# A change to a kernel

A Trainium2 kernel in raw Bass. Each change is traced through the code before it is run; then its result is given, and at the end why.

## The inputs

From the reference program:

~~~python
D_MODEL = 1024
BATCH = 1
SEQ = 256
DEPTH = 2
CHUNK = 64
N_A_LAYERS = DEPTH // 2
N_B_LAYERS = DEPTH - N_A_LAYERS
MIX_WIDTH = D_MODEL
MEM_TOKENS = 256
MEM_HEADS = 4
MEM_WIDTH = D_MODEL // 4
MEM_HEAD_DIM = MEM_WIDTH // MEM_HEADS
A_WIDTH = MIX_WIDTH - MEM_WIDTH
A_HEADS = 4
A_HEAD_DIM = A_WIDTH // A_HEADS
A_CONV = 4
B_HEAD_DIM = 64
B_HEADS = A_WIDTH // B_HEAD_DIM
B_WIDTH = B_HEADS * B_HEAD_DIM
BAND_CHUNKS = 9
BAND = BAND_CHUNKS * CHUNK
KV_PAD = BAND - CHUNK
MAX_REL = 128
REL_SIZE = MAX_REL + CHUNK
D_FF = ((8 * D_MODEL // 3 + 127) // 128) * 128
FFN_CONV = 3
A_IN = 4 * A_WIDTH + 2 * A_HEADS + MEM_WIDTH
B_IN = B_WIDTH + MEM_WIDTH
EPS = 1e-6
GRID_W = 64
CTX_LEN = 256
NA_HEADS = 8
NA_HEAD_DIM = 64
NA_WIDTH = NA_HEADS * NA_HEAD_DIM
NA_KH = 8
NA_KW = 16
HG_HEADS = 4
HG_KEY_DIM = 128
HG_VAL_DIM = 128
HG_KEY = HG_HEADS * HG_KEY_DIM
HG_VAL = HG_HEADS * HG_VAL_DIM
HG_CHUNK = 32
D_FF_2 = 2816
CONV_W = 3
N_EVEN = (DEPTH + 1) // 2
N_ODD = DEPTH // 2
def setup_inputs(seed=0):
    out = dict(first_inputs(seed))
    for name, value in second_inputs(seed + 1).items():
        if name != "x":
            out[name + "_2"] = value
    return out
def setup_inputs(seed=0):
    import zlib
    import numpy as np
    out = dict(_drawn_inputs(seed))
    spreads = {}
    factors = {'a_conv_b': 6.293,
     'ffn_conv_b': 3.687,
     'norm_mix_w_2': 4.556,
     'norm_ffn_w_2': 5.873,
     'na_rpb_2': 8.0,
     'hg_lb_logits_2': 8.0,
     'hg_norm_w_2': 8.0,
     'od_conv_b_2': 64.0,
     'ffn_conv_b_2': 8.0,
     'final_norm_w_2': 8.228}
    for name, (base, spread) in spreads.items():
        noise = np.random.default_rng([zlib.crc32(name.encode()), seed]).standard_normal(out[name].shape)
        drawn = base * np.exp(spread * noise) if base else spread * noise
        out[name] = __import__('jax').numpy.asarray(drawn.astype(out[name].dtype))
    for name, factor in factors.items():
        out[name] = (out[name] * factor).astype(out[name].dtype)
    return out
~~~

## The kernel

This version passes the check below. Parts that the changes do not touch are left out, as marked.

~~~python
import concourse.bass as bass
from concourse import mybir
from contextlib import ExitStack
FP = mybir.dt.float32
FR = mybir.dt.float32r
U32 = mybir.dt.uint32
ACT = mybir.ActivationFunctionType
ALU = mybir.AluOpType
AXX = mybir.AxisListType.X
P = 128
D = 1024
KB = D // P
T = 256
EPS = 1e-6
FF = 2816
NI = FF // 256
RING = 4
SLOTS = 3
TURN = 4
NEG = -1e30
MH, MD = 4, 192
BH = 12
HGH = 4
CH = 32
# ... lines 25 to 29 left out
def beside(order, prefix):
    out = []
    for n, name in enumerate(order):
# ... lines 33 to 36 left out
        elif name not in ("b_out0", "b_out1", "-") and name not in order[:n]:
            kind = "tm" if name[:-1] in ("kv_v", "a_v") else "fm"
            out.append((name, 1, kind, "lat2" if name.startswith("b_q") else "lat"))
            if name == "b_q2":
                out.append(("b_out0", 1, "fm", "mix"))
    return out
STREAM = [
    ("mk0", 1, "fm", "ctx"), ("mv0", 1, "tm", "ctx"),
    ("a_qm", 1, "fm", "lat"), *beside(A_BESIDE, None), ("a_qk", 4, "fm", "lat"), ("a_o", 3, "fm", "lat"),
    ("ada_a", 6, "ada", None), ("mk1", 1, "fm", "ctx"), ("ada_a", 2, "ada", None), ("mv1", 1, "tm", "ctx"), ("a_out", 4, "fm", "mix"), ("ffn0", 3 * NI, "ffn", "lat"),
    ("kv_k0", 1, "fm", "lat"), ("b_qm", 1, "fm", "lat2"), *beside(B_BESIDE, "ada_b"),
# ... lines 48 to 57 stand in the diff
    ("o_cu", 8, "fm", "lat"), ("o_out", 4, "fm", "mix"),
    ("ffn3", 2, "ffn", "lat"), ("ada_f3", 4, "ada", None), ("ffn3", 3 * NI - 2, "ffn", "lat"),
]
class Job:
    def __init__(self, unit, kind, half, src, number, banked, filled):
        self.unit, self.kind, self.half, self.src = unit, kind, half, src
        self.number, self.banked, self.filled = number, banked, filled
def plan():
    jobs, unit, number, banked, last, ada, seen, split = {}, 0, 0, 0, [], {}, 0, [0]
    for name, units, kind, src in STREAM:
        out = jobs.get(name, [])
        if kind == "ada":
            ada[name] = seen
# ... lines 71 to 82 stand in the diff
JOBS, NU, LAST, ADA, SPLIT = plan()
JOBS["e_nv0"], JOBS["e_nv1"] = JOBS["e_nv"][:3], JOBS["e_nv"][3:]
# ... lines 85 to 91 stand in the diff
    return LAST[DENSE[SPLIT[v] - SLOTS]] if SPLIT[v] >= SLOTS else 0
def weight_slot(v):
    return SPLIT[v] % SLOTS
def ahead(v):
# ... lines 96 to 102 stand in the diff
    for n, name in enumerate(order):
        if name == "ada":
            out[n] = ("ada", f"{prefix}{order[:n].count(name)}")
        elif name in ("b_out0", "b_out1"):
# ... lines 107 to 113 left out
VECS = {}
# ... lines 115 to 121 left out
CONS = {}
# ... lines 123 to 127 left out
HCONS = {"m_f": (0, T), "m_b": (T, T), "scan_f": (512, 512), "scan_b": (1024, 512)}
def build(nc, io, out):
    JN = JOBS
    with ExitStack() as ctx:
        def sb(name, shape, dt=FP):
            return ctx.enter_context(nc.sbuf_tensor(name, shape, dt))
        def sem(name):
            return ctx.enter_context(nc.semaphore(name))
        raw = [sb(f"raw{i}", [P, 2048]) for i in range(RING)]
        whi = [sb(f"whi{i}", [P, 2048], FR) for i in range(SLOTS)]
        wlo = [sb(f"wlo{i}", [P, 2048], FR) for i in range(SLOTS)]
        x = sb("x", [P, KB, T])
        t = sb("t", [P, KB, T])
        h_all = sb("h_all", [P, KB, 4 * T], FR)
        h_hi = h_all[:, :, T:3 * T]
        h_lo = h_all[:].rearrange("p k (a b) -> p k a b", b=T)[:, :, 0::3, :]
        mix_hi = sb("mix_hi", [P, KB, T], FR)
# ... lines 145 to 150 stand in the diff
        gw = sb("gw", [P, KB, 8])
        lb = sb("lb", [P, 4, 2, HGH])
        rs = sb("rs", [P, T])
        var = sb("var", [P, T])
        sc = sb("sc", [P, KB, 14])
        rs_col = sb("rs_col", [P, 2])
# ... lines 157 to 159 left out
        mod = sb("mod", [P, 2, 48, 2])
# ... lines 161 to 220 left out
        band = area(7168, BH, 384)
# ... lines 222 to 240 left out
        nbias = area(10752, 48, 64)
# ... lines 242 to 248 left out
        def vc(name, c=0, n=1):
            at = VECS[name][0] + c
            return vec[:, at:at + n]
        def cn(name):
            if name in HCONS:
                return idle(*HCONS[name])
            at, w = CONS[name]
            return con[:, at:at + w]
        def psum(name):
            return ctx.enter_context(nc.psum_tensor(name, [P, 512], FP))
        L = [psum("L0"), psum("L1")]
        Dn = [psum(f"D{i}") for i in range(4)]
        M0 = psum("M0")
# ... lines 262 to 265 left out
        m_cols = M0[:, 0:192].rearrange("p (a b) -> p a b", b=2)
        def tile(h, qb, q, k, w, v, mix, bufs, bias=None, needs=None):
# ... lines 268 to 270 left out
        def rpb_and_zeros(n):
            at = arena[:, 10752 + 64 * n:10752 + 64 * n + T]
# ... lines 273 to 289 left out
        shared = JOBS["e_nv1"][0].banked % 2
        T_N[0]["needs"], T_N[3 - shared]["needs"], T_N[2 + shared]["needs"] = "e_nq", "e_nv0", "e_nv1"
        FB = {0: [L[0], L[1], Dn[2], Dn[3]], 1: [N0, Dn[1], L[0], L[1]], 2: [L[0], L[1], N0, L[0]]}
        def ffn_bank(i, r):
# ... lines 294 to 300 stand in the diff
        raw_used = [sem(f"raw_used{i}") for i in range(RING)]
        unit_hi = sem("unit_hi")
        job_done, job_evac = sem("job_done"), sem("job_evac")
        out_done = sem("out_done")
        dve_step, act_step = sem("dve_step"), sem("act_step")
        R = {n: sem(n) for n in (
            "ones_set", "sc_clear", "cc_ready", "rows_clear", "ada_out", "ada_turned", "ctx_hi", "ctx_lo", "piece_hi", "piece_lo", "sq_done", "ss_done", "rv_done", "rs_done", "t_done",
            "h_hi_done", "h_lo_done", "rs_turn", "ctx_t", "sg_done", "v1_done", "rs1_done", "x_ready", "mod_ready", "q_silu", "o_sig",
            "gate_parts", "gate_copy", "gate_T", "gate_in", "gate_e", "gate_l", "row_ready", "em_exp", "em_ready",
# ... lines 310 to 316 stand in the diff
        def pieces(h):
            b = 3 * (h // 2)
            return (b, b + 1, 0) if h % 2 == 0 else (b + 2, b + 1, 64)
        def evacuated(name):
# ... lines 321 to 324 left out
        def used(v):
            return raw_used[v % RING], v // RING + 1
        def finished(name):
            return JOBS[name][-1].number + 1
        block = ctx.enter_context(nc.Block())
        @block.sync
        def _(sp):
            for i in range(4):
                c = slice(512 * i, 512 * i + 512)
                sp.dma_start(raw[0][:, c], io["units"][0][:, c]).then_inc(ld_first[i] if i < 3 else raw_full[0], 16)
            sp.dma_start(x[:], io["x"]).then_inc(ld["x"], 16)
            sp.dma_start(raw[1][:], io["units"][1]).then_inc(raw_full[1], 16)
            sp.dma_start(vec[:], io["vecs"]).then_inc(ld["vec"], 16)
            sp.dma_start(raw[2][:], io["units"][2]).then_inc(raw_full[2], 16)
            sp.dma_start(gw[:], io["gate"]).then_inc(ld["gate"], 16)
            sp.dma_start(con[:], io["cons"]).then_inc(ld["con"], 16)
            sp.dma_start(raw[3][:], io["units"][3]).then_inc(raw_full[3], 16)
            whole = NU // RING
            with sp.Fori(1, whole) as g:
                for r in range(RING):
                    sp.wait_ge(raw_used[r], g)
                    sp.dma_start(raw[r][:], io["units"][bass.ds(RING * g + r, 1)].rearrange("a p n -> (a p) n")) \
                        .then_inc(raw_full[r], 16)
            for v in range(whole * RING, NU):
                sp.wait_ge(*used(v - RING))
                sp.dma_start(raw[v % RING][:], io["units"][v]).then_inc(raw_full[v % RING], 16)
# ... lines 351 to 356 left out
        def _(gp):
            nc.gpsimd.memset(ones[:], 1.0).then_inc(R["ones_set"], 1)
            nc.gpsimd.memset(sc[:], 0.0).then_inc(R["sc_clear"], 1)
            gp.wait_ge(ld["con"], 16)
            for h in range(MH):
                gp.wait_ge(R["ml_e"], h + 1)
                for c in (0, T):
                    nc.gpsimd.tensor_tensor(m_e[:, c:c + P], m_e[:, c:c + P], cn("causal"), ALU.mult) \
                        .then_inc(R["ml_mask"], 1)
            gp.wait_ge(R["ml_s"], MH)
            gp.dma_start(t[:], io["ctx"]).then_inc(ld["ctx"], 16)
            gp.wait_ge(R["rs_done"], 4)
# ... lines 369 to 374 stand in the diff
            gp.dma_start(nbias, io["nax"]).then_inc(ld["nbias"], 16)
            gp.wait_ge(R["mix_lo_done"], MIX["od"])
            gp.dma_start(final_rows, io["finw"]).then_inc(ld["finw"], 16)
        @block.scalar
        def _(act):
            A = nc.scalar
            made, stats, applied, copied = [0], [0], [0], [0]
            def hi(v):
                act.wait_ge(raw_full[v % RING], 16 * (v // RING + 1))
                if prior_job(v):
                    act.wait_ge(job_done, prior_job(v))
                A.activation(whi[weight_slot(v)][:], raw[v % RING][:], ACT.Copy).then_inc(unit_hi, 1)
            def rows_out():
                name, j = MODS[copied[0]]
                if copied[0] % 4 == 3:
                    act.wait_ge(*used(j.unit))
                    if copied[0] > 3:
                        act.wait_ge(R["ada_turned"], copied[0] // 4)
# ... lines 393 to 399 left out
            def jobs(name, after=None):
                for n, j in enumerate(JOBS[name]):
                    upto(ahead(j.unit))
                    if after:
                        if LAST[j.unit] == j.number + 1:
                            upto(ahead(j.unit) + 1)
                        act.wait_ge(job_evac, j.banked + 1)
                        after(n, j)
# ... lines 408 to 419 left out
            def apply(shift=None, col=0, before=None):
                base = KB * applied[0]
                applied[0] += 1
                if before:
                    act.wait_ge(job_done, before)
                for k in range(KB):
# ... lines 426 to 429 left out
                    else:
                        A.activation(dst, t[:, k, :], ACT.Identity, bias=shift(k)).then_inc(R["h_hi_done"], 1)
# ... lines 432 to 437 left out
            def attention(tl, t0, g0, banks, beside={}, after={}, extra={}):
                pairs = len(tl) // 2
                SB_, PT_, OB = banks
                for s in range(pairs + 3):
                    if s < pairs:
                        for i in (2 * s, 2 * s + 1):
# ... lines 444 to 447 left out
                            A.activation(a["p"][g % 4][:, 0:a["w"]], SB_[g % len(SB_)][:, 0:a["w"]], ACT.Exp,
                                         bias=small[g % 4][:, 0:1], scale=1.0 if a["bias"] is None else -1.0,
# ... lines 450 to 452 left out
                    for i in (2 * s, 2 * s + 1):
                        kind, j = beside.get(i, (None, None))
# ... lines 455 to 468 left out
                        kind, j = beside.get(i - 2, (None, None))
# ... lines 470 to 494 left out
            def ffn(name, f, func, token_rows=False):
# ... lines 496 to 510 left out
                def gate(i):
# ... lines 512 to 612 left out
            A.activation(g_row[0:4, 2, :], g_row[0:4, 2, :], ACT.Ln, bias=1.0).then_inc(R["gate_l"], 1)
# ... lines 614 to 626 left out
            for h in range(MH + 1):
# ... lines 628 to 635 left out
                if h:
                    _, _, pr = pieces(h - 1)
# ... lines 638 to 657 left out
            act.wait_ge(ld["ctx"], 16)
# ... lines 659 to 679 left out
            act.wait_ge(R["lb_in"], 1)
            A.activation(lb[:, 0:2], lb[:, 0:2], ACT.Exp).then_inc(R["lb_exp"], 1)
# ... lines 682 to 696 left out
            for i in range(4):
                act.wait_ge(R["x_ready"], 4 + i + 1)
                square(x, i)
                for c in (2 * i, 2 * i + 1):
                    A.activation(sg[:, c, :], x[:, c, :], ACT.Square, scale=vc("fin_g", c)).then_inc(R["sg_done"], 1)
# ... lines 702 to 710 left out
            def silu(a):
                A.activation(a, a, ACT.Silu).then_inc(R["hgq_silu"], 1)
            def of(name, half=0):
                act.wait_ge(job_evac, JOBS[name][half].banked + 1)
# ... lines 715 to 720 stand in the diff
                    upto(JOBS["e_nv0"][0].unit)
                if e < 2 * HGH:
                    act.wait_ge(R["hg_fg"], e + 1)
                    A.activation(s_b[s], s_fg[s], ACT.Ln).then_inc(R["hg_g"], 1)
                if 0 < e <= 2 * HGH:
                    act.wait_ge(R["hg_att"], e)
                    A.activation(s_kt.rearrange("p a b -> p (a b)"), Dn[1][:], ACT.Copy).then_inc(R["hg_kdt"], 1)
                    if e > 1:
                        rows_out()
                if e < 2 * HGH:
                    act.wait_ge(R["hg_b"], e + 1)
                    if e > 1:
                        act.wait_ge(R["hg_o"], e - 1)
                    A.activation(s_q[s], s_b[s][:, 0:T], ACT.Exp).then_inc(R["hg_e"], 1)
                    A.activation(s_k[s], s_b[s][:, 0:T], ACT.Exp, scale=-1.0).then_inc(R["hg_e"], 1)
                    ends = s_b[s][:, CH - 1:T:CH] if s == 0 else s_b[s][:, 0:T:CH]
                    A.activation(s_dec[s][:], ends, ACT.Exp).then_inc(R["hg_e"], 1)
                    act.wait_ge(R["hg_bd"], e + 1)
                    A.activation(s_bd[s], s_bd[s], ACT.Exp).then_inc(R["hg_e"], 1)
# ... lines 740 to 820 left out
            def row_square(n):
                act.wait_ge(R["x_ready"], 4 * 3 + n + 1)
                A.activation(xt_sq[n], xt[:, n // 2, 512 * (n % 2):512 * (n % 2) + 512], ACT.Square, scale=1.0 / 32.0,
                             accum_out=h_ss[:, n // 2, n % 2:n % 2 + 1]).then_inc(R["fin_sq"], 1)
            def row_root(tb):
                act.wait_ge(R["fin_rv"], tb + 1)
                A.activation(h_rs[:, tb, 0:1], h_rs[:, tb, 0:1], ACT.Sqrt).then_inc(R["fin_rs"], 1)
# ... lines 828 to 835 left out
        def _(dve):
            V = nc.vector
            steps, made, stats, applied, rounded = [0], [0], [0], [0], [0]
            def step(ins):
                ins.then_inc(dve_step, 1)
                steps[0] = steps[0] + 1
            def sync():
                dve.wait_ge(dve_step, steps[0])
# ... lines 844 to 855 left out
            def jobs(name, evac, after={}):
                for n, j in enumerate(JOBS[name]):
                    upto(ahead(j.unit))
                    dve.wait_ge(job_done, j.number + 1)
                    evac(n, j, bank(j)).then_inc(job_evac, 1)
                    if n in after:
                        after[n]()
# ... lines 863 to 930 left out
                                V.tensor_tensor_reduce(b, b, a["bias"], -1.0, 3e38, ALU.add, ALU.min,
                                                       small[g % 4][:, 0:1]).then_inc(R["at_max"], 1)
# ... lines 933 to 980 left out
            def ffn(name, f, offsets, gate=None, scaled=True, g=None, early=None, rows=None):
                u0 = JOBS[name][-1].unit - 3 * NI + 1
                d0 = SPLIT[JOBS[name][0].unit]
                at = VECS["ffn_conv"][0] + 8 * NI * f
# ... lines 985 to 989 left out
                def tap(i, n):
                    def col(c):
# ... lines 992 to 1119 left out
            def qk_conv(n, j, b):
                if n >= 2:
                    dve.wait_ge(R["q_silu"], n - 1)
                at = VECS["a_conv"][0] + 10 * n
# ... lines 1124 to 1132 left out
            def gate_rows():
                dve.wait_ge(R["gate_T"], 1)
                bias = vc("gate_b", 0, 2)[0:4].unsqueeze(2).to_broadcast([4, 2, T])
# ... lines 1136 to 1167 left out
            def output_gate(n):
                j = JOBS["a_o"][n]
                dve.wait_ge(job_done, j.number + 1)
# ... lines 1171 to 1183 left out
            def numerator(h):
                full, half, pr = pieces(h)
# ... lines 1186 to 1224 left out
            for h in range(MH):
                full, half, pr = pieces(h)
                hp = slice(pr, pr + 64)
                V.tensor_tensor(m_hm[:, full, :], ao[:, full, :], m_v[:, h, :], ALU.mult).then_inc(R["ml_h"], 1)
                V.tensor_tensor(m_hm[hp, half, :], ao[hp, half, :], m_v[hp, h, :], ALU.mult).then_inc(R["ml_h"], 1)
            for i in range(2):
                b3 = slice(3 * i, 3 * i + 3)
                dve.wait_ge(R["ml_h"], 4 * i + 4)
                dve.wait_ge(R["mix_hi_done"], MIX["memA"] + i + 1)
# ... lines 1234 to 1242 stand in the diff
                                                vc(name, at, KB), ALU.add, ALU.mult))
                sync()
                if fin is not None:
                    step(V.tensor_tensor(gain[:, fin, :], gain[:, fin, :], vc("fin_g", 0, KB), ALU.mult))
                    sync()
                V.tensor_copy(mod_mark[:], ones[:, 0:1]).then_inc(R["mod_ready"], 1)
                dve.wait_ge(R["mod_ready"], ready)
# ... lines 1250 to 1285 left out
            V.tensor_tensor(lb[:, 1], lg[:, 1], lb[:, 2], ALU.subtract).then_inc(R["lb_in"], 1)
            def ctx_rows(k):
                if k >= 2:
                    c = k - 2
                    dve.wait_ge(R["h_hi_done"], rounded[0] + c + 1)
                    V.scalar_tensor_tensor(h_lo[:, c, 1, :], ctx_t[c % 2], mod[:, 0, c, 1:2],
                                           h_hi[:, c, T:512].bitcast(FP), ALU.add, ALU.subtract).then_inc(R["h_lo_done"], 1)
                    dve.wait_ge(R["h_lo_done"], rounded[0] + c + 1)
                if k < KB:
                    dve.wait_ge(ld["ctx"], 32)
# ... lines 1296 to 1301 left out
            between[5] = lambda: dve.wait_ge(ld["band"], 16)
# ... lines 1303 to 1306 left out
            dve.wait_ge(R["lb_exp"], 1)
# ... lines 1308 to 1328 left out
            for n, j in enumerate(JOBS["e_ff0"]):
                dve.wait_ge(job_done, j.number + 1)
# ... lines 1331 to 1340 left out
            dve.wait_ge(ld["hcons"], 16)
            chunk_mask = [cn("m_f"), cn("m_b")]
            resets = [cn("scan_f"), cn("scan_b")]
            def values(h):
                if h == 2:
                    dve.wait_ge(job_evac, JOBS["e_hi1"][0].banked + 1)
                for tb in range(2):
                    for c in range(4):
                        V.tensor_scalar(s_vb[:, tb, c * P:c * P + P], hv[:, tb, h * P:h * P + P],
                                        cn("row4")[:, c:c + 1], None, ALU.mult).then_inc(R["hg_vb"], 1)
            def forget(e):
                h, d = e // 2, e % 2
                dve.wait_ge(R["hgf_sig"], 4 * (h // 2) + 2 * d + h % 2 + 1)
                V.tensor_scalar(s_fg[d], hf[d][:, h, :], lb[:, 3, d, h:h + 1], lb[:, 2, d, h:h + 1],
                                ALU.mult, ALU.add).then_inc(R["hg_fg"], 1)
            def mask(e):
                dve.wait_ge(R["hg_att"], e + 1)
# ... lines 1358 to 1361 left out
            def decays(e):
                d = e % 2
                dve.wait_ge(R["hg_g"], e + 1)
                order = (lambda ap: ap[:, ::-1]) if d else (lambda ap: ap)
                V.tensor_tensor_scan(order(s_b[d]), order(resets[d]), order(s_b[d]), 0.0, ALU.mult, ALU.add) \
                    .then_inc(R["hg_b"], 1)
                step(V.tensor_scalar(s_fg[d], s_fg[d], -1.0, 1.0, ALU.mult, ALU.add))
                dve.wait_ge(R["hg_b"], e + 1)
# ... lines 1370 to 1374 left out
                V.tensor_tensor(s_bd[d][:, T:512], cend.to_broadcast([P, T]), s_b[d][:, T:512], ALU.subtract) \
                    .then_inc(R["hg_bd"], 1)
# ... lines 1377 to 1391 left out
            def decayed(e):
                h, d = e // 2, e % 2
                dve.wait_ge(R["hgq_silu"], 1 if h < 2 else 3)
                dve.wait_ge(R["hg_e"], 4 * e + 4)
# ... lines 1396 to 1398 left out
                V.tensor_tensor(s_bd[d], s_bd[d], s_fg[d], ALU.mult).then_inc(R["hg_kd"], 1)
# ... lines 1400 to 1406 left out
            def store(j):
                dve.wait_ge(job_done, j.number + 1)
                b = bank(j)[:]
                V.tensor_copy(homes[j], b if j.kind == "fm2" else pair(b)).then_inc(job_evac, 1)
            def store_nq(n):
                j = JOBS["e_nq"][n]
                dve.wait_ge(job_done, j.number + 1)
                V.tensor_scalar(nq[:, 2 * n:2 * n + 2, :], pair(bank(j)[:]), 0.125, None, ALU.mult).then_inc(job_evac, 1)
            forget(0)
            decays(0)
            jobs("e_hi0", lambda n, j, b: V.tensor_copy(hv[:, 2 * n:2 * n + 2, 0:256], pair(b[:])), {0: lambda: decayed(0)})
# ... lines 1418 to 1423 stand in the diff
                    upto(JOBS["e_nq"][1].unit)
                if i == passes + 2:
                    upto(JOBS["e_nv0"][0].unit)
                    store_nq(0)
                if i < passes:
# ... lines 1429 to 1455 left out
                if 0 < i <= passes:
                    states(i - 1)
                if i < passes:
                    decayed(i)
                    upto(H_BESIDE[i][-1].unit)
                if i == passes:
# ... lines 1462 to 1473 stand in the diff
            step(V.memset(n_zero, 0.0))
            sync()
            dve.wait_ge(ld["nbias"], 16)
            attention(T_N, len(T_A) + len(T_B), 10, MIX["hg"], WIDE, BESIDE_N,
                      {JOBS["e_nv1"][0]: lambda b: store_nv(3, None, b)})
            residual("e_out", lambda k: mod[:, 0, 16 + k, 0:1])
# ... lines 1480 to 1484 left out
            jobs("o_b", lambda n, j, b: V.tensor_copy(ogb[:, 2 * n:2 * n + 2, :], pair(b[:])),
                 {2: lambda: modulation(1, 24, 40, 4, [(4, 32, 0, "ffn_w2", KB)])})
# ... lines 1487 to 1490 left out
            def short_conv(n):
                dve.wait_ge(job_evac, JOBS["o_cu"][2 * n + 1].banked + 1)
                at = VECS["od_conv"][0] + 8 * n
# ... lines 1494 to 1503 left out
            for n, j in enumerate(JOBS["o_cu"]):
                upto(j.unit + 2)
                dve.wait_ge(job_done, j.number + 1)
# ... lines 1507 to 1516 left out
            def row_update(n, done):
# ... lines 1518 to 1520 left out
                else:
                    dve.wait_ge(job_done, done)
                step(V.tensor_tensor(y_part[n % 2], Dn[n][:], gate_wide[:, c], ALU.mult))
                sync()
                V.tensor_tensor(xt[:, n // 2, c], xt[:, n // 2, c], y_part[n % 2], ALU.add).then_inc(R["x_ready"], 1)
            def row_moment(tb):
                dve.wait_ge(R["fin_sq"], 2 * tb + 2)
                step(V.scalar_tensor_tensor(h_rs[:, tb, 0:1], h_ss[:, tb, 0:1], EPS, h_ss[:, tb, 1:2], ALU.add, ALU.add))
                sync()
                V.reciprocal(h_rs[:, tb, 0:1], h_rs[:, tb, 0:1]).then_inc(R["fin_rv"], 1)
            def row_scale(n):
                c = slice(512 * (n % 2), 512 * (n % 2) + 512)
                dve.wait_ge(R["fin_rs"], n // 2 + 1)
                V.scalar_tensor_tensor(t_rows[:, n // 2, c], xt[:, n // 2, c], h_rs[:, n // 2, 0:1], final_rows[:, c],
                                       ALU.mult, ALU.mult).then_inc(R["t_done"], 1)
            def final_rows_out(done):
                dve.wait_ge(R["xt_copied"], 4)
                dve.wait_ge(R["gate_copied"], 2)
                dve.wait_ge(ld["finw"], 16)
# ... lines 1540 to 1549 left out
        def _(pe):
# ... lines 1551 to 1560 left out
            def job(j, first=False, h_base=None, mixed=None, parts=(0, 1), order=range(KB), mid=None, begin=True, end=True,
# ... lines 1562 to 1564 left out
                c0, cw = {"lat": (0, T), "lat2": (T, T), "mix": (0, T), "ctx": (T, T), "both": (0, 512)}[j.src]
                if 0 in parts and begin:
                    if ready is None:
                        pe.wait_ge(*used(j.unit))
# ... lines 1569 to 1572 left out
                def product(part, k, start, stop):
# ... lines 1574 to 1581 left out
                    else:
                        dst = b[:, part * 256:part * 256 + 256]
                        at = (c0 if j.kind == "tm" else j.half * T) + part * P
# ... lines 1585 to 1605 left out
            def jobs(name, fresh=False, after={}, mixed=None, order=range(KB), mid=None, begun={}):
                for n, j in enumerate(JOBS[name]):
                    rest = [k for k in order if k not in begun.get(n, ())]
                    job(j, n in begun or n == 0 and (fresh or mixed is not None), h_in[0] if fresh else None, mixed,
                        order=rest, mid=mid, begin=n not in begun)
                    if n == 0 and fresh:
                        h_in[0] += KB
                    if n in after:
                        after[n]()
            def turn(n):
                pe.wait_ge(R["ada_out"], n + 1)
                for c in range(2):
                    ins = mm(m_cols[:, 8 * n + c:8 * n + 8:2, :], ada_row[:, c * P:c * P + P], cn("fold"), start=True, stop=True)
                ins.then_inc(R["ada_turned"], 1)
            def modulate(n, first=False):
                v, u = MODS[n][1].unit, n % 4
                if u == 0 and not first:
                    turn(n // 4 - 1)
                pe.wait_ge(raw_full[v % RING], 16 * (v // RING + 1))
                for i in range(2):
                    for g in range(4):
                        k = 2 * g + i
                        ins = mm(m_rows[32 * g:32 * g + 8, :], sc[:, k, 6 - 2 * u:14 - 2 * u],
                                 raw[v % RING][:, k * 256:k * 256 + 256], start=i == 0 and u == 0, stop=i == 1 and u == 3)
                ins.then_inc(raw_used[v % RING], 1)
# ... lines 1631 to 1650 left out
            def attention(tl, t0, g0, mixbase, banks, beside={}, after={}, mixed=None, lead=False):
# ... lines 1652 to 1655 left out
                for s in range(pairs + 2):
# ... lines 1657 to 1665 left out
                    for i in (2 * s, 2 * s + 1)[lead and s == 0:]:
                        kind, j = beside.get(i, (None, None))
# ... lines 1668 to 1709 left out
            def x_turns():
                for n in range(4):
                    at = (n // 2) * P
# ... lines 1713 to 1723 left out
            def ffn(name, f, mid=None, behind=sums, token_rows=False, then=None):
# ... lines 1725 to 1767 left out
                def down(unit_used, slot, i, first=False):
# ... lines 1769 to 1771 left out
                    if token_rows:
                        for kt in range(2):
                            for n in range(4):
                                at, c = (n // 2) * P, 512 * (n % 2)
# ... lines 1776 to 1786 left out
                def last_down():
# ... lines 1788 to 1792 left out
                    if token_rows:
                        for n in range(4):
                            at, c = (n // 2) * P, 512 * (n % 2)
# ... lines 1796 to 1872 left out
            def scores(h):
                full, half, pr = pieces(h)
# ... lines 1875 to 1895 left out
            for h in range(MH):
                full, half, pr = pieces(h)
# ... lines 1898 to 1933 left out
            def split_entry(ja, jb):
# ... lines 1935 to 1941 left out
                pe.wait_ge(*used(ja.unit))
# ... lines 1943 to 1948 left out
                for k in range(KB):
                    pe.wait_ge(R["h_lo_done"], h_in[0] + k + 1)
                    ins = mm3(ba[:, 0:T], still(0, k), moving(k, 0, T), False, k == KB - 1)
                    if k == KB - 1:
                        ins.then_inc(job_done, 1)
                    ins = mm3(bb[:], still(1, k), moving(k, 0, 512), k == 0, k == KB - 1)
                ins.then_inc(job_done, 1)
# ... lines 1956 to 1967 left out
            for e in range(2 * HGH):
                h, d = e // 2, e % 2
                pe.wait_ge(R["hg_kd"], e + 1)
# ... lines 1971 to 1975 left out
                ins.then_inc(R["hg_att"], 1)
# ... lines 1977 to 1982 left out
                pe.wait_ge(R["hg_kdt"], e + 1)
                if d == 0:
                    pe.wait_ge(R["hg_vb"], 8 * h + 8)
                if e % 4 == 0:
                    pe.wait_ge(job_evac, stored("e_hi0" if e == 0 else "e_hi1"))
# ... lines 1988 to 2005 left out
                for tb in range(2):
                    for c in range(4):
                        at = (4 * tb + c) * CH
                        ins = mm(N0[c * CH:c * CH + CH, tb * P:tb * P + P], s_q[d][:, at:at + CH], s_st[:, 4 * tb + c, :],
                                 start=False, stop=d == 1, skip_group_check=True)
                ins.then_inc(R["hg_o"], 1)
                if e and H_ADA[e][2] is not None:
                    modulate(H_ADA[e][2])
# ... lines 2014 to 2020 stand in the diff
            residual("e_out", lambda k: MIX["hg"] + (k + 1 if k < 4 else 0), [4, 5, 6, 7, 0, 1, 2, 3])
            for n in range(4):
                modulate(ADA["ada_f2"] + n, n == 0)
# ... lines 2024 to 2037 stand in the diff
    from concourse.bass_utils import run_bass_kernel_spmd as run
    a = {k: np.asarray(v) for k, v in inputs.items()}
    def rows(m):
        return np.ascontiguousarray(m.T.reshape(KB, P, -1).transpose(1, 0, 2))
    def cols(v):
        v = v.reshape(v.shape[:-1] + (-1, P))
# ... lines 2044 to 2047 left out
    def ffn_units(first, second, down):
# ... lines 2049 to 2053 left out
        return np.stack(out + [d[NI - 1]])
    wa, e, o = a["a_w_in"][0], a["ev_w_in_2"][0], a["od_w_in_2"][0]
    ev = [units(e[:, 512 * i:512 * i + 512]) for i in range(8)]
    oc, ou = units(o[:, D:2 * D]), units(o[:, 2 * D:])
    mem_kv = [units(a["mem_w_kv"][l]) for l in range(2)]
    ada = [units(a["ada_w_2"][l]) for l in range(2)]
# ... lines 2060 to 2065 stand in the diff
    bo = units(a["b_w_out"][0])
    by_name.update(b_q2=np.stack([bw[2], bo[0]]), ada7=np.stack([late[7], bo[1]]))
    beside_b = [by_name[n].reshape(-1, P, 2048) for n in dict.fromkeys(side) if n not in ("b_out0", "b_out1", "-")]
    up, up2 = a["ffn_w_up"], a["ffn_w_up_2"]
    f2, f3 = [ffn_units(up2[l][:, :FF], up2[l][:, FF:], a["ffn_w_down_2"][l]) for l in range(2)]
    ob = units(o[:, :D])
    stream = [
        mem_kv[0],
        units(wa[:, 3080:]), units(wa[:, 1536:2304]), units(wa[:, :1536]), units(wa[:, 2304:3072]), ada[0][:6], mem_kv[1][:1], ada[0][6:8], mem_kv[1][1:],
        units(a["a_w_out"][0]),
# ... lines 2076 to 2083 stand in the diff
    ]
    def taps(w, b, order):
        return np.concatenate([cols(w[list(order)]).transpose(0, 2, 1), cols(b)[:, :, None]], axis=2)
    CAUSAL, CENTRED = (2, 1, 0), (1, 0, 2)
# ... lines 2088 to 2114 left out
    consts = {
        "ident": np.eye(P, dtype=f32), "causal": (q <= k).astype(f32),
        "m_f": np.tile((same & (q <= k)).astype(f32), (1, 2)), "m_b": np.tile((same & (q >= k)).astype(f32), (1, 2)),
# ... lines 2118 to 2121 left out
    hcons = np.concatenate([consts[n] for n in HCONS], axis=1)
    relx = np.pad(a["b_rel_bias"][0][:, ::-1], ((0, 0), (127, 193)), mode="edge")
    band = np.concatenate([relx[:, P * (1 - b) + 127 - i[:, None] + np.arange(P * (b + 1))[None]] for b in range(2)],
                          axis=2).transpose(1, 0, 2)
    late = (np.arange(384) // 64 == 1) | (np.arange(384) // 64 == 5)
    band = np.where((i[:, None] < 64)[:, :, None] & late[None, None], f32(NEG), band)
    rpb = np.pad(a["na_rpb_2"][0][:, 4:11, :], ((0, 0), (0, 0), (48, 48)))
    row, col = (1 - i // 64)[:, None, None] + np.arange(6)[None, :, None], (63 - c[:, None, None]) + cc[None]
    inside = ((cc >= start) & (cc < start + 16))[:, None, None, :]
    nax = np.where(inside, rpb[:, row, col].transpose(1, 0, 2, 3), f32(NEG)).reshape(P, 48, 64)
    arrays = {
# ... lines 2133 to 2141 stand in the diff
        io[n] = nc.dram_tensor(f"in_{n}", arrays[n].shape, FP, kind="ExternalInput").ap()
    out = nc.dram_tensor("out_0", (2, P, D), FP, kind="ExternalOutput").ap()
    build(nc, io, out)
    r = run(nc, [{f"in_{n}": v for n, v in arrays.items()}], core_ids=[0])
    got = r.results[0]["out_0"]
    return got.reshape(1, T, D)
~~~

## The check

Each version is built for the chip and then run in the instruction-level simulator with its race detector on. The run must end, and the outputs must be finite and agree with the reference within bounds. A version can fail by a data race, a semaphore race, a deadlock, NaN or inf, wrong values, a read of memory that it has not written, or a refusal by the build. The simulator fills memory that was never written with NaN and refuses most reads of bytes that still belong to an earlier tile.

## Change 1, to the kernel above

~~~diff
--- before.py
+++ after.py
@@ -48,10 +48,13 @@
     ("b_out2", 2, "fm", "mix"), ("ffn1", 3 * NI, "ffn", "lat"),
     ("e_ff0", 1, "fm2", "both"), ("e_fb0", 1, "fm2", "both"), ("ada_bd", 3, "ada", None), ("e_hq0", 1, "fm", "lat"),
     ("e_hi0", 1, "tm2", "both"), ("e_ff1", 1, "fm2", "both"),
-    ("e_hg0", 1, "fm", "lat"), ("e_hq1", 1, "fm", "lat"), ("ada_h0", 1, "ada", None),
-    ("e_fb1", 1, "fm2", "both"), ("ada_h1", 2, "ada", None), ("e_hi1", 1, "tm2", "both"), ("ada_h2", 3, "ada", None),
-    ("e_hg1", 1, "fm", "lat"), ("ada_h3", 1, "ada", None), ("e_nk0", 1, "fm2", "both"), ("ada_h4", 3, "ada", None),
-    ("e_nk1", 1, "fm2", "both"), ("ada_h5", 7, "ada", None),
+    ("e_hg0", 1, "fm", "lat"), ("col_0", 1, "col", None), ("e_hq1", 1, "fm", "lat"), ("ada_h0", 1, "ada", None),
+    ("e_fb1", 1, "fm2", "both"), ("col_1", 1, "col", None), ("ada_h1", 2, "ada", None),
+    ("e_hi1", 1, "tm2", "both"), ("col_2", 1, "col", None), ("ada_h2", 2, "ada", None),
+    ("e_hg1", 1, "fm", "lat"), ("col_3", 1, "col", None), ("e_nk0", 1, "fm2", "both"), ("ada_h3", 1, "ada", None),
+    ("col_4", 1, "col", None), ("ada_h4", 1, "ada", None), ("col_5", 1, "col", None),
+    ("e_nk1", 1, "fm2", "both"), ("ada_h5", 1, "ada", None), ("col_6", 1, "col", None), ("ada_h6", 1, "ada", None),
+    ("col_7", 1, "col", None),
     ("e_nq", 2, "fm", "lat"), ("e_nv", 2, "tm2", "both"),
     ("e_out", 4, "fm", "mix"), ("ffn2", 2, "ffn", "lat"), ("ada_f2", 4, "ada", None), ("ffn2", 3 * NI - 2, "ffn", "lat"),
     ("o_b", 2, "fm", "lat"), ("ada_o", 4, "ada", None), ("o_b", 2, "fm", "lat"),
@@ -71,12 +74,12 @@
             seen += units
         for u in range(units):
             for half in range(2 if kind.endswith("2") else 1):
-                fills = kind not in ("ada", "ffn")
+                fills = kind not in ("ada", "col", "ffn")
                 out.append(Job(unit + u, kind, half, src, number, banked if fills else None, banked))
-                number += kind != "ada"
+                number += kind not in ("ada", "col")
                 banked += fills
             last.append(number)
-            split.append(split[-1] + (kind != "ada"))
+            split.append(split[-1] + (kind not in ("ada", "col")))
         jobs[name] = out
         unit += units
     return jobs, unit, last, ada, split
@@ -85,7 +88,8 @@
 JOBS["b_out"] = JOBS["b_out0"] + JOBS["b_out1"] + JOBS["b_out2"]
 B_BEGUN = {n: (6, 7, 0, 1, 2, 3, 4) for n in range(2)}
 MODS = [(n, j) for n in ADA for j in JOBS[n]]
-ADA_UNITS = {j.unit for _, j in MODS}
+COLS = [JOBS[f"col_{n}"][0].unit for n in range(8)]
+ADA_UNITS = {j.unit for _, j in MODS} | set(COLS)
 DENSE = [v for v in range(NU) if v not in ADA_UNITS]
 FILLS = {j.unit: len(JOBS[n]) for n in ("ada_bd", "ada_o") for j in JOBS[n]}
 def prior_job(v):
@@ -96,7 +100,7 @@
     return v + 2 + FILLS.get(v + 2, 0)
 H_BESIDE = [JOBS["e_ff1"], JOBS["e_hg0"] + JOBS["e_hq1"], JOBS["e_fb1"], JOBS["e_hi1"],
             [JOBS["e_hg1"][0], JOBS["e_nk0"][0]], [JOBS["e_nk0"][1]], [JOBS["e_nk1"][0]], [JOBS["e_nk1"][1]]]
-H_ADA = [(), (0, None, 1), (2, None, 3), (4, 5, 6), (7, 8, None), (9, 10, 11), (12, None, 13), (14, 15, 16)]
+H_ADA = [(), (0, None, 1), (2, None, None), (3, 4, None), (5, None, None), (6, None, None), (7, None, None), (8, None, None)]
 H_ADA = [[n if n is None else ADA["ada_h0"] + n for n in p] for p in H_ADA]
 def pieces_beside(order, prefix):
     out = {}
@@ -145,6 +149,8 @@
         mix_lo = sb("mix_lo", [P, KB, T], FR)
         hd_hi = sb("hd_hi", [P, 2, T], FR)
         hd_lo = sb("hd_lo", [P, 2, T], FR)
+        c_row = sb("c_row", [P, D])[:]
+        col_sums = sb("col_sums", [P, 16])
         vec = sb("vec", [P, NVEC])
         con = sb("con", [P, NCON])
         ones = sb("ones", [P, P])
@@ -294,7 +300,7 @@
             return FB[i if isinstance(i, int) and i < 2 else 2][r]
         NARROW = ([Dn[0], Dn[1]], [Dn[2][:, 0:T], Dn[2][:, T:512]], [N0[:, 0:T], Dn[3][:, 0:T]])
         WIDE = ([Dn[0], Dn[1], L[0], L[1]], [Dn[2][:], Dn[3][:]], [N0[:, 0:T], m_rows])
-        ld = {n: sem(f"ld_{n}") for n in ("x", "vec", "con", "gate", "ctx", "band", "nbias", "hcons", "finw")}
+        ld = {n: sem(f"ld_{n}") for n in ("x", "vec", "con", "gate", "ctx", "band", "nbias", "hcons", "finw", "crow")}
         raw_full = [sem(f"raw_full{i}") for i in range(RING)]
         ld_mem = [sem(f"ld_mem{i}") for i in range(4)]
         ld_first = [sem(f"ld_first{i}") for i in range(3)]
@@ -310,7 +316,7 @@
             "acol_T", "acol_ready", "ml_s", "ml_arg", "ml_e", "ml_mask", "ml_p", "ml_num", "ml_sq", "ml_ss",
             "ml_post", "ml_rv", "ml_rs", "ml_h", "mix_hi_done", "mix_lo_done", "ffn_half", "ffn_low", "ffn_free", "ffn_y", "ffn_h", "ffn_act", "hdh_done", "hdl_done", "down_done",
             "at_sc", "at_max", "at_exp", "at_nrm", "at_tp", "at_pt", "at_o", "hgf_sig", "hgq_silu",
-            "xt_turned", "xt_copied", "gate_turned", "gate_copied", "fin_sq", "fin_rv", "fin_rs", "lb_in", "lb_exp", "hg_fg", "hg_g", "hg_b", "hg_bd", "hg_e", "hg_kd", "hg_vb", "hg_att", "hg_kdt",
+            "c_row_ready", "xt_turned", "xt_copied", "gate_turned", "gate_copied", "fin_sq", "fin_rv", "fin_rs", "lb_in", "lb_exp", "hg_fg", "hg_g", "hg_b", "hg_bd", "hg_e", "hg_kd", "hg_vb", "hg_att", "hg_kdt",
             "hg_am", "hg_u", "hg_st", "hg_o", "hg_sq", "hg_rv", "hg_rs", "hg_sc", "hg_tr", "hg_h", "od_h")}
         MIX = {"memA": 2, "ml": 4, "memB": 6, "B": 12, "hg": 16, "na": 20, "od": 24}
         N_FINAL = 5
@@ -369,6 +375,8 @@
             gp.dma_start(band, io["band"]).then_inc(ld["band"], 16)
             gp.wait_ge(R["at_o"], len(T_A) + 8)
             gp.dma_start(ctxx, io["ctx"]).then_inc(ld["ctx"], 16)
+            gp.wait_ge(job_done, finished("ffn1"))
+            gp.dma_start(c_row, io["crow"]).then_inc(ld["crow"], 16)
             gp.wait_ge(R["h_lo_done"], KB * 7)
             gp.dma_start(t[:].rearrange("p k n -> p (k n)")[:, 0:1536], io["hcons"]).then_inc(ld["hcons"], 16)
             gp.wait_ge(R["mix_lo_done"], MIX["hg"])
@@ -715,6 +723,8 @@
             jobs("e_ff0", lambda n, j: f_sig(0, n if j.half == 0 else 1))
             jobs("e_fb0", lambda n, j: f_sig(1, n if j.half == 0 else 1))
             jobs("e_hq0", lambda n, j: silu(hq[:, 0:2, :]))
+            act.wait_ge(ld["crow"], 16)
+            A.activation(c_row, c_row, ACT.Silu).then_inc(R["c_row_ready"], 1)
             for e in range(2 * HGH + 3):
                 s = e % 2
                 if e == 2 * HGH + 1:
@@ -1234,9 +1244,10 @@
                 V.tensor_tensor(mix_lo[:, b3, :], m_hm[:, b3, :], mix_hi[:, b3, :].bitcast(FP), ALU.subtract) \
                     .then_inc(R["mix_lo_done"], 1)
             def modulation(layer, c0, c1, ready, gains, fin=None):
-                dve.wait_ge(R["ada_turned"], 6 * layer + c1 // 8)
+                at = 48 * layer + c0 - (16 if layer and c0 >= 24 else 0)
+                dve.wait_ge(R["ada_turned"], (at + c1 - c0) // 8)
                 bias = vc("ada_b", 48 * layer + c0, c1 - c0).unsqueeze(2).to_broadcast([P, c1 - c0, 2])
-                step(V.tensor_tensor(mod[:, layer, c0:c1, :], m_cols[:, 48 * layer + c0:48 * layer + c1, :], bias, ALU.add))
+                step(V.tensor_tensor(mod[:, layer, c0:c1, :], m_cols[:, at:at + c1 - c0, :], bias, ALU.add))
                 sync()
                 for slot, blk, c, name, at in gains:
                     step(V.scalar_tensor_tensor(gain[:, slot, :], mod[:, layer, blk:blk + KB, c], 1.0,
@@ -1418,6 +1429,18 @@
             upto(H_BESIDE[0][-1].unit)
             dve.wait_ge(job_evac, stored("e_hi0"))
             values(0)
+            def columns(n):
+                r, f = COLS[n] % RING, COLS[n] // RING + 1
+                dve.wait_ge(R["c_row_ready"], 1)
+                dve.wait_ge(raw_full[r], 16 * f)
+                for half in range(2):
+                    w = raw[r][:, half * D:half * D + D]
+                    ins = V.tensor_tensor_reduce(w, w, c_row, 1.0, 0.0, ALU.mult, ALU.add,
+                                                 col_sums[:, 2 * n + half:2 * n + half + 1])
+                    if half:
+                        ins.then_inc(raw_used[r], 1)
+                    else:
+                        step(ins)
             passes = 2 * HGH
             for i in range(1, passes + 4):
                 if i == passes + 1:
@@ -1462,12 +1485,18 @@
                     upto(JOBS["e_nq"][0].unit)
                 if i % 2 == 0 and i < passes:
                     values(i // 2)
+                if i <= passes:
+                    columns(i - 1)
             upto(ahead(JOBS["e_nq"][1].unit))
             store_nq(1)
             def noise_columns():
-                dve.wait_ge(R["ada_turned"], 9)
+                dve.wait_ge(R["ada_turned"], 7)
                 modulation(0, 16, 48, 2, [(2, 32, 0, "ffn_w2", 0)])
-                modulation(1, 0, 24, 3, [(3, 8, 0, "mix_w2", KB)])
+                for n in (4, 7):
+                    dve.wait_ge(*used(COLS[n]))
+                step(V.tensor_tensor(mod[:, 1, 8:24, 0], col_sums[:], vc("ada_b", 56, 16), ALU.add))
+                sync()
+                modulation(1, 0, 8, 3, [(3, 8, 0, "mix_w2", KB)])
             def store_nv(n, j, b):
                 return V.tensor_copy(nv[:, 2 * (n % 2):2 * (n % 2) + 2, 256 * (n // 2):256 * (n // 2) + 256], pair(b[:]))
             jobs("e_nv0", store_nv, {1: noise_columns})
@@ -2014,7 +2043,7 @@
             job(JOBS["e_nq"][0])
             head_turn(HGH - 1, True)
             job(JOBS["e_nq"][1])
-            jobs("e_nv0", after={1: lambda: turn(8)})
+            jobs("e_nv0", after={1: lambda: turn(6)})
             pe.wait_ge(R["mix_lo_done"], MIX["hg"])
             pe.wait_ge(R["mod_ready"], 3)
             attention(T_N, len(T_A) + len(T_B), 10, MIX["hg"], WIDE, BESIDE_N)
@@ -2024,14 +2053,14 @@
             ffn("ffn2", 2)
             for n in range(3):
                 modulate(ADA["ada_o"] + n)
-            jobs("o_b", fresh=True, after={0: lambda: modulate(ADA["ada_o"] + 3), 1: lambda: turn(10)})
+            jobs("o_b", fresh=True, after={0: lambda: modulate(ADA["ada_o"] + 3), 1: lambda: turn(8)})
             jobs("o_cu")
             residual("o_out", lambda k: MIX["na"] + k // 2 + 1)
             x_turns()
             pe.wait_ge(R["mod_ready"], 4)
             for n in range(4):
                 modulate(ADA["ada_f3"] + n, n == 0)
-            ffn("ffn3", 3, behind=None, token_rows=True, then=lambda: turn(11))
+            ffn("ffn3", 3, behind=None, token_rows=True, then=lambda: turn(9))
 def kernel(**inputs):
     import numpy as np
     import concourse.bacc as bacc
@@ -2060,6 +2089,7 @@
     kv, bw = units(a["w_kv"]), units(a["b_w_in"][0])
     side = [n if n != "ada" else f"ada{B_BESIDE[:i].count(n)}" for i, n in enumerate(B_BESIDE)]
     late = np.concatenate([ada[0][8:], ada[1]])
+    col = a["ada_w_2"][1][:, D:3 * D].T.reshape(8, 2, P, D).transpose(0, 2, 1, 3).reshape(8, P, 2048)
     by_name = {f"ada{n}": late[n] for n in range(8)}
     for n in range(3):
         by_name.update({f"kv_k{n}": kv[n], f"kv_v{n}": kv[3 + n], f"b_q{n}": bw[n]})
@@ -2076,8 +2106,9 @@
         ffn_units(up[0][:, FF:], up[0][:, :FF], a["ffn_w_down"][0]),
         kv[:1], bw[3:4], *beside_b, bo[2:],
         ffn_units(up[1][:, FF:], up[1][:, :FF], a["ffn_w_down"][1]),
-        ev[4][:1], ev[5][:1], late[8:11], ev[3][:1], ev[6][:1], ev[4][1:], ev[7][:1], ev[3][1:], late[11:12],
-        ev[5][1:], late[12:14], ev[6][1:], late[14:17], ev[7][1:], late[17:18], ev[1][:1], late[18:21], ev[1][1:], late[21:28],
+        ev[4][:1], ev[5][:1], late[8:11], ev[3][:1], ev[6][:1], ev[4][1:], ev[7][:1], col[:1], ev[3][1:], late[11:12],
+        ev[5][1:], col[1:2], late[12:14], ev[6][1:], col[2:3], late[14:16], ev[7][1:], col[3:4], ev[1][:1], late[16:17],
+        col[4:5], late[17:18], col[5:6], ev[1][1:], late[18:19], col[6:7], late[19:20], col[7:],
         ev[0], ev[2], units(a["ev_w_out_2"][0]), f2[:2], late[28:32], f2[2:],
         ob[:2], late[32:36], ob[2:], np.stack([oc, ou], 1).reshape(8, P, 2048), units(a["od_w_out_2"][0]),
         f3[:2], late[36:], f3[2:],
@@ -2133,9 +2164,9 @@
         "x": rows(a["x"][0]), "mem": rows(a["mem"][0]), "ctx": rows(a["ctx_2"][0]),
         "vecs": vecs, "cons": cons, "gate": wa[:, 3072:3080].reshape(KB, P, 8).transpose(1, 0, 2),
         "units": np.concatenate(stream), "hcons": hcons, "band": band, "nax": nax,
-        "finw": np.broadcast_to(a["final_norm_w_2"], (P, D)),
+        "crow": np.broadcast_to(a["c_2"][0], (P, D)), "finw": np.broadcast_to(a["final_norm_w_2"], (P, D)),
     }
-    nc = bacc.Bacc("TRN2", target_bir_lowering=False, num_devices=1, dynamic_dma_scratch_size=8192)
+    nc = bacc.Bacc("TRN2", target_bir_lowering=False, num_devices=1, dynamic_dma_scratch_size=4096)
     io = {}
     for n in arrays:
         arrays[n] = np.ascontiguousarray(arrays[n])
~~~

### Trace

1. Hunks, in order.
- `STREAM`: 17 "ada" units of the H section become 9 "ada" and 8 "col" units; the dense order is unchanged.
- `plan()`: "col" gives no job number, no bank and no split slot.
- `COLS`, `ADA_UNITS`; `H_ADA` now holds indices 0..8.
- New SBUF `c_row` [128,1024] and `col_sums` [128,16].
- New semaphores `ld["crow"]` and `c_row_ready`.
- gpsimd: one more DMA. ACT: one Silu in place.
- DVE: `modulation` offset and count, `columns(n)`, `noise_columns`.
- PE: `turn(6)`, `turn(8)`, `turn(9)`.
- Host: `col`, stream order, `crow`, scratch 8192 to 4096.

2. Do the host units follow `STREAM`? `late` is ada[0][8:] (16 units) plus ada[1] (24). The H section takes late 11, 12-13, 14-15, 16, 17, 18, 19, which is 1+2+2+1+1+1+1 = 9. Then `late[28:32]` follows. Skipped are 20..27, which are ada[1][4:12], columns 1024..3071, exactly `D:3*D`. Interleaving ev[7], col0, ev[3][1:], late 11, ev[5], col1 and so on matches name by name, ending at late 19, `col[7:]`. NU is unchanged.

3. Layout of a column unit. `.T` gives [2048,1024]; the reshape to (8,2,P,D) and transpose to (8,P,2,D) puts output column 256n+128·half+p in partition p. `columns` puts its sum into `col_sums[:, 2n+half]`, so the 16 columns are blocks 8..23 of layer 1. The bias is `vc("ada_b", 56, 16)` = 48+8. The blocks agree.

4. Turn counts. MODS before the H section: 8 (`ada_a`) + 8 (`ada_b`) + 3 = 19. After H it is 28, or 7 turns, so `turn(6)` is the last. `ada_f2` makes 32 (turn 7), `ada_o` 36 (`turn(8)`), `ada_f3` 40 (`turn(9)`).
`modulation(0,16,48)`: at 16, wait 6. `(1,0,8)`: at 48, wait 7. `(1,24,40)`: at 48+24-16 = 56, wait 9, and turns 7 and 8 write columns 56..71. For 40..48, at is 72 and the wait is 10. The loop variable `at` in `gains` shadows the offset only after its last use. The numbers close.

5. Units relative to `e_ff0` = 0: e_hi0 6, ff1 7, hg0 8, col0 9, hq1 10, ada idx0 11, fb1 12, col1 13, idx1,2 14,15, hi1 16, col2 17, idx3,4 18,19, hg1 20, col3 21, nk0 22, idx5 23, col4 24, idx6 25, col5 26, nk1 27, idx7 28, col6 29, idx8 30, col7 31, nq 32,33, nv 34,35. Unit v loads once v-4 is used, in order. Can DVE wait for a load held up by its own later `columns`?
- Before the loop `upto` reaches 8; that needs 4.
- i=1: `upto(10)` needs 6; then col0 (9).
- i=2: `upto(12)` needs 8; then col1.
- i=3: `upto(16)` needs 12, with 13 needing col0: done.
- i=4: `upto(22)` needs 18 (PE, first slot of e=3) and 17 for unit 21: col2 was done at i=3. Then col3.
- i=5: col4 (24) needs 20.
- i=6: `upto(27)` needs 23 (PE, e=4, first slot); then col5.
- i=7: col6 (29) needs 25 (e=5).
- i=8: `upto(32)` needs 28 (e=6); then col7 (31) needs 27.
- i=9 and 10: 33 needs col6; 34 needs 30 (e=7). 35 needs col7.
No printed wait points at a later `columns`.

6. The other direction: PE `modulate` waiting for a raw load behind a column unit. e=1 third slot, unit 14, needs 13 loaded, hence col0 at the end of DVE i=1. The printed DVE work of i=1 serves pass 0 and `decayed(1)`. e=3: unit 18 needs col1 (i=2). e=4: unit 23 needs col2 (i=3). e=5: unit 25 needs col3 (i=4). e=6: unit 28 needs col4 (i=5). e=7: unit 30 needs col5 (i=6). Each lies at least one pass back. The middle DVE lines and ACT's `upto` calls are left out, so their finer order is not visible.

7. Do turns in the loop still find their copied rows? idx1 is MODS 20, u=0, third slot of e=1: same as before. idx5 is MODS 24, u=0, first slot of e=4, and needs the copy of idx4 from e=3's second slot. The old idx9 had the same relation (e=5 first, idx8 in e=4's second). ACT's unconditional `if e > 1: rows_out()` fits first slots, which all remain filled. The other calls are left out; old `None`s stood in both other slots, so 17 copies there required calls conditional on the table.

8. `c_row`: the gpsimd DMA writes all 1024 columns, ACT waits `ld["crow"]` 16, then Silu increments `c_row_ready`, and DVE waits 1. gpsimd's wait on `finished("ffn1")` precedes `h_lo_done` 7·KB. No wait of ffn1 depends on this DMA. The host row is silu(c), multiplied by untransformed weights; how `sc` is built is left out.

9. Legality of the reduce: the form (out, in0, in1, scale, init, op0, op1, accumulator) repeats the attention call's. All operands are fp32 SBUF over 128 partitions, out equals in0 element for element, and init 0 with add gives the sum.

10. Refill race? Half 0 writes `raw[r]` in place and increments only `dve_step`; half 1 increments `raw_used`. SP refills the whole slot after `raw_used`. The Trainium skill's memory page on PSUM calls the VectorE queue strict FIFO, and its VectorE page says the next op, if held, starts after the pipe drains; that same page denies read-after-write visibility without a wait. Here the demand is that the first write precedes the completion of a second, 1024-element instruction. That holds physically; a detector stricter than in-order completion would object.

11. Read of `col_sums`: `modulation(0,...)` calls `sync()`, covering every half-0 step. For half 1, the waits name col4 and col7. The rest: `raw_full` of 33 implies 29 used (col6, and slot-mates col0..3), and 34 implies 30, hence 26 (col5). DVE has waited on those in `upto`. All 16 sums are ordered before the add; `step` and `sync()` then precede the gain read of `mod[:,1,8:16,0]`. Column 1 of these blocks is no longer written; the printed layer-1 gain uses c=0 and the residual form uses `0:1`.

12. `raw_used` increments now come from a third place. The increment for v+4 follows its load, which followed SP's wait for v, so no two compete. `SPLIT` and `prior_job` skip columns, so weight slots keep their rotation.

13. Space: +4096 +64 bytes against -4096 of scratch, a net 64 bytes. The total cannot be formed because the arena and vector sizes are left out. The gpsimd loads use long contiguous rows, so few descriptors fall on the smaller ring.

14. Weighing: stream order, turns, ring waits and reads of the sums all agree. The riskiest new access is the in-place write of half 0 before SP's refill, closed by half 1's `ins.then_inc(raw_used[r], 1)` on an in-order engine. Less likely faults are a hidden ACT order giving a hang and the 64 extra bytes. The forecast is a pass.

Verdict before the run: it passes the check (chance of passing: 77 in 100).

### Result

The version passed the check. It also gave the right result on a Trainium2 chip.

## Why change 1 passed

A near version failed with a data race:

~~~text
PsumBankConflict: PSUM bank conflict (core 0): DVE READ(M0) and the earlier PE WRITE(M0) both use PSUM bank 6, partitions 0-31, and nothing orders them: the earlier instruction is PE instruction #5740 and engine DVE is only synchronized with PE instructions through #5738.
Prior Instruction I-12194 :  PE Matmult out=[dt.float32@M0_set+98:[[512, 128], [4, 4], [1, 2]]] in=[dt.float32@con_set+260:[[268, 128], [1, 8]], dt.float32@ada_row_set+128:[[256, 128], [1, 128]]] start_tensor_calc=True stop_tensor_calc=True tile_size=(128, 128) tile_position=(0, 0)  update:S[ada_turned]++1
[cut]
~~~

From that version to this one:

~~~diff
--- before.py
+++ after.py
@@ -1491,4 +1491,5 @@
             store_nq(1)
             def noise_columns():
+                dve.wait_ge(R["ada_turned"], 7)
                 modulation(0, 16, 48, 2, [(2, 32, 0, "ffn_w2", 0)])
                 for n in (4, 7):
~~~

The fragile place is the pair `jobs("e_nv0", after={1: lambda: turn(6)})` on PE and `jobs("e_nv0", store_nv, {1: noise_columns})` on DVE. Both follow job 1, so DVE can start reading while PE turns.

`modulation(0, 16, 48, ...)` computes `at` = 16 and waits for (16 + 32) / 8 = 6. It reads `m_cols` columns 16 to 47. `turn(6)` is the seventh turn and writes columns 48 to 55 of the same M0 bank. The addresses are disjoint, yet a PSUM bank admits one engine at a time per quadrant. That rule comes from the PSUM page, and the message applies it.

The first line of `noise_columns`, `dve.wait_ge(R["ada_turned"], 7)`, holds the read back until the seventh turn completes. Without that line DVE waits only for 6. The message names the PE write at `M0_set+98`, which is 2·(8·6+1), the c = 1 matmul of `turn(6)` with `ada_turned`++. It says DVE is synchronized only through #5738, while the write is #5740. The before version had 9 with `turn(8)`; the change moved both, to 7 and 6.

After the turn, `pe.wait_ge(R["mod_ready"], 3)` keeps the attention off M0 until DVE has read. The in-place column products also stay safe, since `raw_used` follows the second half.

The trace in hindsight. The passing forecast rested on steps 4, 5, 10 and 11. One sentence in step 8 is false as worded: the host row `crow` is the plain `c_2`, and the Silu is applied on the chip by ACT. The slip does not change the forecast. The gap is in step 4: it recounts 6 for `modulation(0,16,48)` and 7 turns, then closes on "The numbers close" without asking whether the seventh turn shares a bank with that read. The wait for 7 in `noise_columns` is never quoted, and step 14 ranks the raw slot as riskiest instead.

Steps 5, 6, 7, 11 and 13 lean partly on left-out lines: the `upto` bodies, the middle DVE and ACT lines, and the arena sizes. The result settles the doubts about a hidden hang and the 64 extra bytes. It also shows that the detector accepts the half-0 write of step 10.

To carry over. When a change renumbers counted waits on PSUM results, compare each VectorE read with the next TensorE write in the same bank and quadrant, not only with the writes of the columns it reads.
